# A change to a kernel

A Trainium2 kernel in Tile. Each change is traced through the code before it is run; then its result is given, and at the end why.

## The inputs

From the reference program:

~~~python
D_MODEL = 1024
BATCH = 1
SEQ = 512
DEPTH = 2
CHUNK = 64
Q_BLOCK = 128
N_A_LAYERS = DEPTH // 2
N_B_LAYERS = DEPTH - N_A_LAYERS
SSM_GROUP = 16
N_GROUPS = D_MODEL // SSM_GROUP
SSM_STATE = 64
HEAD_DIM = 64
N_HEADS = D_MODEL // HEAD_DIM
D_FF = 2816
CONV_W = 3
EPS = 1e-6
DT_MIN = 1e-3
DT_MAX = 1e-1
N_B_LAYERS_2 = DEPTH // 2
N_A_LAYERS_2 = DEPTH - N_B_LAYERS_2
SSM_EXPAND = 2
SSM_D_INNER = SSM_EXPAND * D_MODEL
SSM_HEAD_DIM = 64
SSM_HEADS = SSM_D_INNER // SSM_HEAD_DIM
SSM_GROUPS = 8
SSM_HEADS_PER_GROUP = SSM_HEADS // SSM_GROUPS
SSM_STATE_2 = 128
SSM_CONV = 4
SSM_CONV_DIM = SSM_D_INNER + 2 * SSM_GROUPS * SSM_STATE_2
SSM_IN_DIM = 2 * SSM_D_INNER + 2 * SSM_GROUPS * SSM_STATE_2 + SSM_HEADS
SSD_CHUNK = CHUNK
DIFF_HEAD_DIM = 64
DIFF_V_DIM = 2 * DIFF_HEAD_DIM
DIFF_HEADS = D_MODEL // DIFF_V_DIM
DIFF_WIDTH = DIFF_HEADS * DIFF_V_DIM
KV_DIM = DIFF_HEADS * 2 * DIFF_HEAD_DIM + DIFF_WIDTH
ALIBI_MAX_EXP = 8.0
EPS_2 = 1e-5
def setup_inputs(seed=0):
    out = dict(first_inputs(seed))
    for name, value in second_inputs(seed + 1).items():
        if name != "x":
            out[name + "_2"] = value
    return out
def setup_inputs(seed=0):
    import zlib
    import numpy as np
    out = dict(_drawn_inputs(seed))
    spreads = {}
    factors = {'a_norm': 4.833,
     'a_lam_re': 8.0,
     'kv_norm': 4.156,
     'k_norm': 8.0,
     'b_norm': 8.0,
     'b_q_norm': 8.0,
     'ffn_conv_b': 3.42,
     'a_conv_b_2': 6.801,
     'a_d_skip_2': 3.691,
     'kv_norm_g_2': 4.271,
     'b_norm_g_2': 4.195,
     'b_lambda_2': 8.0,
     'b_sub_g_2': 7.287}
    for name, (base, spread) in spreads.items():
        noise = np.random.default_rng([zlib.crc32(name.encode()), seed]).standard_normal(out[name].shape)
        drawn = base * np.exp(spread * noise) if base else spread * noise
        out[name] = __import__('jax').numpy.asarray(drawn.astype(out[name].dtype))
    for name, factor in factors.items():
        out[name] = (out[name] * factor).astype(out[name].dtype)
    return out
~~~

## The kernel

This version passes the check below. Parts that the changes do not touch are left out, as marked.

~~~python
import math
from contextlib import ExitStack
import numpy as np
import concourse.bass as bass
import concourse.tile as tile
from concourse import mybir
F32 = mybir.dt.float32
F32R = mybir.dt.float32r
BF16 = mybir.dt.bfloat16
I32 = mybir.dt.int32
AF = mybir.ActivationFunctionType
ALU = mybir.AluOpType
AX = mybir.AxisListType
PSUM = bass.MemoryType.PSUM
P = 128
T = 512
D = 1024
KD = D // P
# ... lines 19 to 21 left out
EPS2 = 1e-5
# ... lines 23 to 25 left out
def weave(main, side):
# ... lines 27 to 35 left out
    if main is not None:
        for _ in main:
            pass
def run(gen):
    for _ in gen:
        pass
class Net:
    def __init__(self, ctx, tc, a, out):
# ... lines 44 to 48 left out
        self.xp = pool("xs", 1)
        self.wraw = pool("wraw", 3)
        self.whl = pool("whl", 4)
        self.small = pool("small", 4)
# ... lines 53 to 59 left out
        self.slot, self.due = 0, {}
        self.pending = []
        self.h, self.xh, self.xl = [None] * 8, [None] * 8, [None] * 8
# ... lines 63 to 66 left out
    def consts(self):
        nc = self.nc
        c = self.load("cst", [P, P + 1])
        self.ident = c[:, 0:P]
        self.sgn = c[:, P : P + 1]
        self.ones = self.const.tile([P, P], F32, name="ones")
        nc.gpsimd.memset(self.ones, 1.0)
    def ps(self, name):
        return self.psp.tile([P, 512], F32, tag="ps", name=name)
    def wput(self, src, kk, n, gain=None, pool=False):
# ... lines 77 to 82 left out
        self.wseq.append(load)
# ... lines 84 to 88 left out
    def wgate(self):
        self.wseq.append(None)
# ... lines 91 to 102 left out
    def wfetch(self, into=None, eng=None):
        while len(self.wloads) < 2 and self.wpos < len(self.wseq):
# ... lines 105 to 109 left out
            self.wloads.append(self.wseq[self.wpos]())
            self.wpos += 1
        if self.wloads:
            self.wready.append(self.wloads.pop(0)(into, eng))
        return bool(self.wloads)
    def wget(self, n=1, ahead=3):
# ... lines 116 to 118 left out
        for _ in range(n):
# ... lines 120 to 124 left out
    def mm3(self, ps, pairs, first=True, last=True):
        nc = self.nc
        n = len(pairs)
        for i, (lh, ll, rh, rl) in enumerate(pairs):
            nc.tensor.matmul(ps, lh, rh, start=first and i == 0, stop=False)
            nc.tensor.matmul(ps, lh, rl, start=False, stop=False)
            nc.tensor.matmul(ps, ll, rh, start=False, stop=last and i == n - 1)
# ... lines 132 to 136 left out
    def at(self, n, f):
        self.due.setdefault(max(n, self.slot), []).append(f)
# ... lines 139 to 142 left out
    def g_tr(self, w, name, done, c0=0, xs=None, ps=None, ks=None, last=True):
# ... lines 144 to 147 left out
        xh, xl = xs or (self.xh, self.xl)
        for q in range(0, len(ks), 2):
            part = ks[q : q + 2]
            self.mm3(ps, [(w[k][0][:, c0 : c0 + P], w[k][1][:, c0 : c0 + P], xh[k], xl[k]) for k in part],
                     first and q == 0, last and q + 2 >= len(ks))
# ... lines 153 to 157 left out
    def g_nat(self, w, done, n=256, lag=0):
        tiles = []
        for i in range(4):
            tiles.append(self.ps(f"nat{i}")[:, 0:n])
            ts = slice(i * P, (i + 1) * P)
            self.mm3(tiles[i], [(self.xh[k][:, ts], self.xl[k][:, ts], *w[k]) for k in range(8)])
# ... lines 164 to 169 left out
    def tr_tile(self, w, name, c0=0, xs=None):
        r = []
        run(self.g_tr(w, name, r.append, c0, xs))
# ... lines 173 to 179 left out
    def out_tiles(self, pool, n):
        if n < 4:
            return (pool.tile([P, T], F32R, tag=f"oh{n}", name="oh"), pool.tile([P, T], F32R, tag=f"ol{n}", name="ol"))
        return (self.xp.tile([P, T], F32R, tag=f"xh{n}", name="oh"), self.xp.tile([P, T], F32R, tag=f"xl{n}", name="ol"))
# ... lines 184 to 188 left out
        xs = ([t[0] for t in outs[o : o + n]], [t[1] for t in outs[o : o + n]])
# ... lines 190 to 194 left out
    def g_out_early(self, outs, held, o=4, n=2):
        xs = ([t[0] for t in outs[o : o + n]], [t[1] for t in outs[o : o + n]])
        for q in range(2):
            w = self.wget(ahead=1)
            for r in range(2):
                ps = yield from self.g_tr(w, "po", None, r * P, xs, None, range(n), False)
                held.append((w, ps))
    def out_last(self, outs, held, post, o=4, n=2):
        xs = ([t[0] for t in outs[o : o + 4]], [t[1] for t in outs[o : o + 4]])
# ... lines 204 to 232 left out
    def rsqrt(self, m, n, tag, out=None):
        y = self.small.tile([P, n], F32, tag=f"rsy{n}", name=f"y_{tag}")
        t = self.small.tile([P, n], F32, tag=f"rst{n}", name=f"t_{tag}")
# ... lines 236 to 240 left out
    def square(self, j, perm=False, eng=None):
# ... lines 242 to 244 left out
        if j == 0:
            self.ssq = self.rp.tile([P, T], F32, tag="ssq", name="ssq")
            nc.scalar.activation(out=v(self.ssq), in_=h, func=AF.Square)
        else:
            sq = self.rp.tile([P, T], F32, tag=f"sq{j % 2}", name="sq")
            nc.scalar.activation(out=v(sq), in_=h, func=AF.Square)
            (eng or (nc.vector if j == 7 else nc.gpsimd)).tensor_tensor(out=self.ssq, in0=self.ssq, in1=sq, op=ALU.add)
    def split_x(self, j, gain=None, perm=False):
        nc = self.nc
        hi = self.xp.tile([P, T], F32R, tag=f"xh{j}", name=f"xh{j}")
        lo = self.xp.tile([P, T], F32R, tag=f"xl{j}", name=f"xl{j}")
        self.xh[j], self.xl[j] = hi, lo
# ... lines 257 to 263 left out
        else:
            g = gain[:, j : j + 1]
            nc.scalar.mul(out=hi, in_=h, mul=g)
            nc.vector.scalar_tensor_tensor(out=lo, in0=h, scalar=g, in1=hi.bitcast(F32),
                                           op0=ALU.mult, op1=ALU.subtract)
    def stats_rows(self, eps):
        nc = self.nc
        ps = self.ps("ps_ssq")
        for i in range(4):
            nc.tensor.matmul(ps[:, i : i + 1], self.ssq[:, i * P : (i + 1) * P], self.ones[:, 0:1],
                             start=True, stop=True)
        m = self.small.tile([P, 4], F32, tag="ms", name="ms")
        nc.vector.tensor_scalar(out=m, in0=ps[:, 0:4], scalar1=1.0 / D, scalar2=eps, op0=ALU.mult, op1=ALU.add)
        self.rsqrt(m, 4, "n", self.rn)
        nc.vector.tensor_scalar(out=self.rn2, in0=self.rn, scalar1=0.5, scalar2=None, op0=ALU.mult)
    def stats_bcast(self):
        nc = self.nc
        dg = self.rp.tile([P, 4, P], F32, tag="sq0", name="diag")
        nc.vector.tensor_tensor(out=dg, in0=self.ident.unsqueeze(1).to_broadcast([P, 4, P]),
                                in1=self.rn.unsqueeze(2).to_broadcast([P, 4, P]), op=ALU.mult)
        pb = self.ps("pb")
        nc.tensor.matmul(pb, self.ones, dg.rearrange("p i t -> p (i t)"), start=True, stop=True)
        nc.vector.tensor_copy(self.rb, pb)
    def stats(self, eps, bcast=True, skip=None):
        self.rn = self.small.tile([P, 4], F32, tag="rn", name="rn")
        self.rn2 = self.small.tile([P, 4], F32, tag="rn2", name="rn2")
        todo = [lambda: self.stats_rows(eps)]
        if bcast:
            self.rb = self.rp.tile([P, T], F32, tag="rb", name="rb")
            todo.append(self.stats_bcast)
# ... lines 294 to 307 left out
    def pair_inputs(self, pool, tmp, k, gain):
# ... lines 309 to 314 left out
        nc.scalar.mul(out=r, in_=x[:, R], mul=g0)
# ... lines 316 to 338 left out
    def ffn_body(self, i, gain, post, wk, ap, wc):
        nc, tc, at = self.nc, self.tc, self.at
# ... lines 341 to 346 left out
        parts = [[] for _ in range(6)]
        weights = [{} for _ in range(NF)]
# ... lines 349 to 353 left out
        def mul(e, o, x, y):
            e.tensor_tensor(out=o, in0=x, in1=y, op=ALU.mult)
# ... lines 356 to 394 left out
        def act(f, b, gp, scaled, val):
            gc = []
            def tap0():
                gc.append(wk.tile([P, T], F32, tag="gc", name="gc"))
# ... lines 399 to 404 left out
            def product():
                mul(v, gc[0], gc[0], self.rb)
                mul(v, gc[0], gc[0], val())
            def high():
                h_, l_ = (ap.tile([P, T], F32R, tag=t, name=t) for t in ("ah", "al"))
                parts[f // 4].append((h_, l_))
# ... lines 411 to 427 left out
        def pair(f):
# ... lines 429 to 442 left out
            act(f, b, lambda: gp, lambda: mul(v, gp[:, 2:], gp[:, 2:], self.rb), lambda: val)
# ... lines 444 to 454 left out
        x11, x21, x22 = ([(self.xh[k][:, c], self.xl[k][:, c]) for k in range(k0, k0 + 4)]
# ... lines 456 to 462 left out
        def scaled():
            first.append(padded())
            mul(v, first[0][:, 2:], pg, self.rb)
        act(0, base[0], lambda: first[0], scaled, lambda: pv)
        E = mybir.EngineType
        with tc.manual_schedule(engines={E.PE, E.DVE, E.Activation, E.Pool}):
            for f in range(1, NF):
                base.append(self.slot)
# ... lines 471 to 485 left out
        xs = tuple([t[r] for t in parts[5]] for r in range(2))
# ... lines 487 to 527 left out
    def s5_setup(self, wa, wk, par, start, mid):
# ... lines 529 to 546 left out
        c2 = float(np.float32(np.round((2 * math.pi - c1) * 2**23) / 2**23))
        c2 = float(np.uint32(np.float32(2 * math.pi - c1).view(np.uint32) & np.uint32(0xFFFFF000)).view(np.float32))
# ... lines 549 to 598 left out
        for x, n in ((er, "erh"), (ei, "eih")):
# ... lines 600 to 604 left out
            eh.append(y)
        er, ei = eh
        ph = []
        for n in range(8):
# ... lines 609 to 615 left out
            if n >= 2:
                ph.append((fr, fi))
# ... lines 618 to 656 left out
    def s5_u12(self, wk, b, t):
        t["u12"] = tuple(self.s5tmp.tile([P, 4, 8, 8], F32, tag=f"u{n}", name="u") for n in range(2))
        _, as_, bc_, bs = self.s5_phases(b)
# ... lines 660 to 674 left out
    def s5_phase(self, wk, b, t):
        ch = wk.tile([P, 2, 4, 8, 8], F32, tag="ch", name="ch")
        ac, _, bc_, bs = self.s5_phases(b)
# ... lines 678 to 690 left out
    def s5_turn(self, t):
# ... lines 692 to 694 left out
        for q in range(2):
            pt = self.ps("pt_v")
            for g in range(4):
                nc.tensor.transpose(pt[:, g * P : (g + 1) * P],
                                    vt[:, 4 * q + g].rearrange("p s h -> p (s h)"), self.ident)
# ... lines 700 to 710 left out
    def s5_lt(self, b, t):
# ... lines 712 to 715 left out
        nc.gpsimd.tensor_tensor(out=dd, in0=self.ident[0:16, 0:16].unsqueeze(1).to_broadcast([16, 8, 16]),
# ... lines 717 to 722 left out
    def s5_u(self, wk, b, t, n1):
# ... lines 724 to 726 left out
        for q in range(2):
            pu = self.ps("pu")
            for g in range(4):
                nc.tensor.transpose(pu[0:64, P * g : P * g + P],
                                    n1[:, 8 * (b % 4) + 4 * q + g].rearrange("c i h -> c (i h)"), self.ident)
# ... lines 732 to 734 left out
    def s5_swap(self, wk, src, name):
        nc = self.nc
        o = self.s5late.tile([P, 512], F32, tag="sw", name=name)
        for r in range(2):
            nc.scalar.mul(out=o[64 * r : 64 * r + 64], in_=src[64 - 64 * r : 128 - 64 * r], mul=1.0 - 2.0 * r)
# ... lines 740 to 768 left out
    def s5_y(self, t):
# ... lines 770 to 772 left out
        for q in range(2):
            py = self.ps("py")
            t["py"].append(py)
# ... lines 776 to 786 left out
    def s5_z(self, wk, b, t):
# ... lines 788 to 790 left out
        for s in range(8):
            nc.tensor.transpose(pz[:, 64 * s : 64 * s + 64], n2[:, s].rearrange("c g h -> c (g h)"),
                                self.ident[0:64, 0:64])
        t["ge"] = ge = self.s5late.tile([P, T], F32, tag="rr", name="ge")
        nc.scalar.activation(out=ge, in_=pz, func=AF.Gelu_apprx_tanh)
        hi = self.xp.tile([P, T], F32R, tag=f"xh{b}", name=f"gh{b}")
        lo = self.xp.tile([P, T], F32R, tag=f"xl{b}", name=f"gl{b}")
# ... lines 798 to 808 left out
    def s5(self, gain, post):
        nc, tc = self.nc, self.tc
        with tc.tile_pool(name="s5a", bufs=1) as wa, tc.tile_pool(name="s5n", bufs=2) as wn, \
                tc.tile_pool(name="s5b", bufs=2) as wk, tc.tile_pool(name="s5g", bufs=3) as self.s5big, \
                tc.tile_pool(name="s5t", bufs=1) as self.s5tmp:
            with tc.tile_pool(name="s5s", bufs=1) as ws:
# ... lines 815 to 821 left out
                def mid():
                    w = self.wget(2)
                    for i in range(4):
                        first.append(self.ps(f"nat{i}")[:, 0:256])
                        ts = slice(i * P, (i + 1) * P)
                        self.mm3(first[i], [(self.xh[k][:, ts], self.xl[k][:, ts], *w[k]) for k in range(8)])
                self.s5_setup(wa, ws, self.s5_par, start, mid)
            self.s5l = []
            for i in range(2):
                lt = wa.tile([P, 8, P], F32, name=f"lt{i}")
                nc.gpsimd.memset(lt, 0.0)
                self.s5l.append(lt)
            with tc.tile_pool(name="s5l", bufs=1) as self.s5late:
                self.s5_body(wk, wn, first, post)
    def s5_body(self, wk, wn, first, post):
# ... lines 837 to 839 left out
        def evac(c):
            return lambda i, ps: nc.scalar.mul(out=n1[c // 2][:, 16 * (c % 2) : 16 * (c % 2) + 16, i, :],
                                               in_=ps.rearrange("c (g h) -> c g h", g=16), mul=self.rn[:, i : i + 1])
        t = [{} for _ in range(10)]
        held = []
        def hold(into=None, eng=None):
            if not self.wready:
                self.wfetch(into, eng)
            held.append([self.wget(ahead=0), None, 0])
# ... lines 849 to 857 left out
        run(self.g_nat(self.wget(2), lambda i, ps: first.append(ps)))
# ... lines 859 to 971 left out
    def sb_heads(self, wk, nat, p, name, gain):
        nc = self.nc
        ps = self.ps(f"pt_{name}")
        for i in range(4):
            nc.tensor.transpose(ps[:, i * P : (i + 1) * P], nat[:, i, p * P : (p + 1) * P], self.ident)
        return self.stack(wk, name, lambda o, p: nc.scalar.mul(out=o, in_=ps[p], mul=gain[p]),
# ... lines 978 to 988 left out
    def sb_weights_of(self, wk, ps, segs):
# ... lines 990 to 996 left out
        for off, n in segs:
            nc.vector.tensor_tensor_scan(out=r[:, off : off + n][:, ::-1],
                                         data0=self.ones[:, 0:1].to_broadcast([P, n]),
# ... lines 1000 to 1004 left out
    def sb(self, gains, post):
# ... lines 1006 to 1008 left out
        with tc.tile_pool(name="sbk", bufs=1) as kp, tc.tile_pool(name="sbv", bufs=2) as vp, \
# ... lines 1010 to 1012 left out
            nc.gpsimd.tensor_copy(self.identb, self.ident)
# ... lines 1014 to 1016 left out
            gq8 = self.small.tile([P, 1], F32, tag="gq8", name="gq8")
# ... lines 1018 to 1020 left out
            def proj(u):
# ... lines 1022 to 1028 left out
                for nm in ("k", "q"):
                    x = un[nm] = kp.tile([P, 4, 256], F32, tag=f"{nm}n", name=f"{nm}n")
                    ss = self.small.tile([P, 16], F32, tag=f"ss_{nm}", name=f"ss_{nm}")
                    def evac(i, ps, x=x, ss=ss):
                        nc.scalar.mul(out=x[:, i], in_=ps, mul=self.rn[:, i : i + 1])
                        if i % 2:
                            while todo:
                                todo.pop(0)()
                            todo.append(self.head_square(op, x, ss, i // 2))
                    yield from steps(self.g_nat(self.wget(2), evac, lag=2 if u == 0 and nm == "k" else 0))
                    todo.append(lambda x=x, ss=ss, nm=nm: self.head_norm(x, ss, EPS1, nm))
                un["v"] = vv = vp.tile([P, 4, 4, 2, 64], F32R, tag="v", name="v")
                def evac(i, ps):
                    x = ps.rearrange("p (h d) -> p h d", h=4)
                    nc.scalar.mul(out=vv[:, i, :, 0], in_=x, mul=self.rn[:, i : i + 1])
                    nc.vector.scalar_tensor_tensor(out=vv[:, i, :, 1], in0=x, scalar=self.rn[:, i : i + 1],
# ... lines 1045 to 1056 left out
            def rows(u, p, hh, st):
# ... lines 1058 to 1064 left out
                w.append(t[:, P:])
                ps = self.ps("z3")
                self.sb_scores(ps, 0, q, k, hh, 3)
                w.append(self.sb_weights_of(wk, ps, ((0, 512),)))
            def turn(st):
                wT = st["wT"] = {}
                def tr(ps, off, hh, s):
                    for i in range(s, 4):
                        nc.tensor.transpose(ps[:, off + (i - s) * P : off + (i - s + 1) * P],
                                            st[hh][i][:, s * P : (s + 1) * P], self.ident)
                def fin(ps, nm, where):
                    h_ = (op if nm == "c" else wk).tile([P, 512], F32R, tag=f"wh{nm}", name="wh")
                    l_ = (op if nm == "c" else wk).tile([P, 512], F32R, tag=f"wl{nm}", name="wl")
                    nc.scalar.copy(h_, ps)
                    nc.vector.tensor_tensor(out=l_, in0=ps, in1=h_.bitcast(F32), op=ALU.subtract)
                    for hh, s, o in where:
                        n = (4 - s) * P
                        wT[hh, s] = (h_[:, o : o + n], l_[:, o : o + n])
                psc = self.ps("wtc")
                for hh in range(2):
                    ps = self.ps("wta")
                    tr(ps, 0, hh, 0)
                    fin(ps, "a", ((hh, 0, 0),))
                    ps = self.ps("wtb")
                    tr(ps, 0, hh, 1)
                    tr(ps, 3 * P, hh, 3)
                    fin(ps, "b", ((hh, 1, 0), (hh, 3, 3 * P)))
                    tr(psc, 256 * hh, hh, 2)
                fin(psc, "c", ((0, 2, 0), (1, 2, 256)))
            def values(u, p, st):
# ... lines 1095 to 1110 left out
                outs.append((oh, ol))
            def side():
                st = [{} for _ in range(8)]
                for n in range(9):
# ... lines 1115 to 1123 left out
                    if n > 0:
                        turn(st[n - 1])
# ... lines 1126 to 1171 left out
    def mamba(self, post):
        nc, tc = self.nc, self.tc
        v, g_ = nc.vector, nc.gpsimd
        with tc.tile_pool(name="mbc", bufs=1) as wc, tc.tile_pool(name="mbw", bufs=2) as wk, \
# ... lines 1176 to 1187 left out
            self.mm3(pd[0:32, :], [(*w[k], self.xh[k], self.xl[k]) for k in range(8)])
# ... lines 1189 to 1196 left out
            def decays_in():
                ps = self.ps("p_dtt")
                for i in range(4):
                    nc.tensor.transpose(ps[:, 32 * i : 32 * i + 32], dT[:, i * P : (i + 1) * P], self.ident[0:32, 0:32])
                z = wk.tile([P, 4, 32], F32, tag="at", name="dt_z")
                for i in range(4):
                    v.scalar_tensor_tensor(out=z[:, i], in0=ps[:, 32 * i : 32 * i + 32], scalar=self.rn[:, i : i + 1],
# ... lines 1204 to 1215 left out
            def decays_of():
                ps = self.ps("p_dec")
                for c in range(4):
                    for n, m in enumerate((tri[:, P:], triu, self.ones)):
# ... lines 1220 to 1225 left out
            def proj(g):
# ... lines 1227 to 1232 left out
                def evac_z(i, ps):
                    r2 = self.rn2[:, i : i + 1]
                    th = wk.tile([P, 256], F32, tag="zt", name="zt")
                    nc.scalar.activation(out=th, in_=ps, func=AF.Tanh, scale=r2)
                    nc.scalar.mul(out=sz[:, i], in_=ps, mul=r2)
# ... lines 1238 to 1240 left out
            def inside(g, c):
# ... lines 1242 to 1245 left out
                at = wk.tile([P, 2, 4, P], F32R, tag="at", name="at")
# ... lines 1247 to 1249 left out
                nc.tensor.transpose(pt[:, P : 2 * P], gr["xs0"][:, cs], self.ident)
                nc.tensor.transpose(pt[:, 2 * P : 3 * P], gr["xs1"][:, cs], self.ident)
                nc.tensor.transpose(pt[:, 0:P], bT[:, cs], self.ident)
# ... lines 1253 to 1274 left out
            def step(g, c):
# ... lines 1276 to 1278 left out
                if c == 0:
                    gr["u"] = wk.tile([P, 4, 256], F32, tag="u", name="u")
                    gr["ss"] = self.small.tile([P, 4], F32, tag="mbss", name="mbss")
# ... lines 1282 to 1312 left out
            def norm(g):
                gr = groups[g]
                ss, u = gr["ss"], gr["u"]
                v.tensor_scalar(out=ss, in0=ss, scalar1=1.0 / 256, scalar2=EPS2, op0=ALU.mult, op1=ALU.add)
                rs = self.rsqrt(ss, 4, "mb")
                for c in range(4):
                    nc.scalar.mul(out=u[:, c], in_=u[:, c], mul=rs[:, c : c + 1])
            def output(g):
                for r in range(2):
                    pt = self.ps("p_yT")
                    for c in range(4):
                        nc.tensor.transpose(pt[:, c * P : (c + 1) * P], groups[g]["u"][:, c, r * P : (r + 1) * P], self.ident)
                    n = 2 * g + r
                    gg = gng[:, n : n + 1]
                    pool, th, tl = (yp, f"yh{n % 8}", f"yl{n % 8}") if g < 6 else (self.xp, f"xh{n - 12}", f"xl{n - 12}")
                    h_ = pool.tile([P, T], F32R, tag=th, name="yh")
                    l_ = pool.tile([P, T], F32R, tag=tl, name="yl")
                    nc.scalar.mul(out=h_, in_=pt, mul=gg)
                    v.scalar_tensor_tensor(out=l_, in0=pt, scalar=gg, in1=h_.bitcast(F32), op0=ALU.mult, op1=ALU.subtract)
                    outs.append((h_, l_))
# ... lines 1333 to 1393 left out
    def diff(self, gains, post):
# ... lines 1395 to 1397 left out
        with tc.tile_pool(name="dfc", bufs=1) as wc, tc.tile_pool(name="dfk", bufs=2) as kp, \
# ... lines 1399 to 1416 left out
            def proj(u):
# ... lines 1418 to 1421 left out
                def g_heads(nm, scale):
                    def done(ps):
                        t = sp.tile([P, T], F32, tag="s", name="kq")
                        v.scalar_tensor_tensor(out=t, in0=ps, scalar=scale, in1=self.rb, op0=ALU.mult, op1=ALU.mult)
                        heads[nm].append(self.stack(kq, nm, lambda o, p: nc.scalar.copy(o, t[p]),
                                                    lambda o, p, h: g_.tensor_tensor(out=o, in0=t[p], in1=h.bitcast(F32),
                                                                                     op=ALU.subtract)))
                    for _ in range(2):
                        yield from self.g_tr(self.wget(), f"p_{nm}", done)
                def evac_v(i, ps):
                    x = ps.rearrange("p (h e) -> p h e", h=2)
                    nc.scalar.mul(out=vv[:, i, :, 0], in_=x, mul=self.rn[:, i : i + 1])
                    v.scalar_tensor_tensor(out=vv[:, i, :, 1], in0=x, scalar=self.rn[:, i : i + 1],
                                           in1=vv[:, i, :, 0].bitcast(F32), op0=ALU.mult, op1=ALU.subtract)
                def evac_g(i, ps):
                    th = sp.tile([P, 256], F32, tag="s", name="th")
                    nc.scalar.activation(out=th, in_=ps, func=AF.Tanh, scale=self.rn2[:, i : i + 1])
                    nc.scalar.mul(out=sg[:, i], in_=ps, mul=self.rn2[:, i : i + 1])
# ... lines 1440 to 1447 left out
            def scores(u, hl, st):
# ... lines 1449 to 1451 left out
                nc.scalar.mul(out=bias, in_=dist, mul=2.0 ** -(2 * u + hl + 1))
                st["rs"] = sm.tile([P, 4], F32, tag="rs", name="rs")
                st["w"] = [None] * 4
                for i in range(4):
# ... lines 1456 to 1459 left out
                    for r in range(2):
# ... lines 1461 to 1468 left out
                        es.append(s)
# ... lines 1470 to 1474 left out
                    v.reciprocal(out=iv, in_=sums)
                    cc = sm.tile([P, 1], F32, tag="cc", name="cc")
                    v.tensor_tensor(out=cc, in0=iv[:, 1:2], in1=nlam, op=ALU.mult)
                    v.tensor_tensor(out=cc, in0=cc, in1=sums[:, 0:1], op=ALU.mult)
                    v.tensor_copy(st["rs"][:, i : i + 1], iv[:, 0:1])
                    w = wc.tile([P, n], F32, tag=f"w{i}", name=f"w{i}")
                    v.scalar_tensor_tensor(out=w, in0=es[1][:, 0:n], scalar=cc, in1=es[0][:, 0:n],
                                           op0=ALU.mult, op1=ALU.add)
                    st["w"][i] = w
                    yield
            def weights(st):
                st["wT"] = wT = {}
                for nm, parts in (("a", ((0, 0),)), ("b", ((1, 0), (3, 3 * P))), ("c", ((2, 0),))):
                    ps = self.ps("wt")
                    tot = 0
                    for s, off in parts:
                        for i in range(s, 4):
                            nc.tensor.transpose(ps[:, off + (i - s) * P : off + (i - s + 1) * P],
                                                st["w"][i][:, s * P : (s + 1) * P], self.ident)
                        tot += (4 - s) * P
                    h_ = wc.tile([P, tot], F32R, tag=f"wh{nm}", name="wh")
                    l_ = wc.tile([P, tot], F32R, tag=f"wl{nm}", name="wl")
                    nc.scalar.copy(h_, ps[:, 0:tot])
                    v.tensor_tensor(out=l_, in0=ps[:, 0:tot], in1=h_.bitcast(F32), op=ALU.subtract)
                    for s, off in parts:
                        wT[s] = (h_[:, off : off + (4 - s) * P], l_[:, off : off + (4 - s) * P])
            def values(u, hl, st):
                _, vv, sg = units[u]
                cols = slice(hl * P, hl * P + P)
                st["on"] = on = wk.tile([P, 4, P], F32, tag="on", name="on")
                ss = sm.tile([P, 4], F32, tag="ss", name="ss")
                sq = wc.tile([P, P], F32, tag="sq", name="sq")
                rs = st["rs"]
                for i in range(4):
                    if i % 2 == 0:
                        po = self.ps("po")
                    o = po[:, i % 2 * 256 : i % 2 * 256 + 256]
                    for s in range(i + 1):
                        for r in range(2):
                            nc.tensor.matmul(o, st["wT"][s][r][:, (i - s) * P : (i - s + 1) * P],
                                             vv[:, s, hl].rearrange("p a e -> p (a e)"),
                                             start=(s, r) == (0, 0), stop=(s, r) == (i, 1))
                    nc.scalar.copy(on[:, i], o[:, 0:P])
                    v.tensor_tensor(out=on[:, i], in0=on[:, i], in1=o[:, P:], op=ALU.add)
                    nc.scalar.activation(out=sq, in_=on[:, i], func=AF.Square, scale=rs[:, i : i + 1],
                                         accum_out=ss[:, i : i + 1])
                v.tensor_scalar(out=ss, in0=ss, scalar1=1.0 / P, scalar2=EPS2, op0=ALU.mult, op1=ALU.add)
                y = self.rsqrt(ss, 4, "df")
                v.tensor_tensor(out=y, in0=y, in1=rs, op=ALU.mult)
                e = v if (u, hl) == (3, 1) else g_
                e.tensor_tensor(out=on, in0=on, in1=sg[:, :, cols], op=ALU.mult)
                e.tensor_tensor(out=on, in0=on, in1=y.unsqueeze(2).to_broadcast([P, 4, P]), op=ALU.mult)
            def output(u, hl, st):
                pt = self.ps("p_oT")
                for i in range(4):
                    nc.tensor.transpose(pt[:, i * P : (i + 1) * P], st["on"][:, i], self.ident)
                h_, l_ = self.out_tiles(wc, 2 * u + hl)
                nc.scalar.mul(out=h_, in_=pt, mul=gsub)
                v.scalar_tensor_tensor(out=l_, in0=pt, scalar=gsub, in1=h_.bitcast(F32), op0=ALU.mult, op1=ALU.subtract)
                outs.append((h_, l_))
            def side():
                st = [{} for _ in range(8)]
                for n in range(10):
                    sc = scores(n // 2, n % 2, st[n]) if n < 8 else iter(())
                    for i in range(4):
                        next(sc, None)
                        if i == 1 and 1 <= n < 9:
                            weights(st[n - 1])
                        if i == 3 and 1 <= n < 9:
                            values((n - 1) // 2, (n - 1) % 2, st[n - 1])
                        if i == 2 and n >= 2:
                            output((n - 2) // 2, n % 2, st[n - 2])
                        yield Net.SH[min(n, 6)]
            def main():
                for u in range(1, 4):
                    yield from proj(u)
                yield from self.g_out(outs)
                yield from self.g_out(outs, 4, 2)
            run(proj(0))
            weave(main(), side())
# ... lines 1555 to 1579 stand in the diff
    def pairs(w, n):
        return f(w.reshape(8, P, 2, n, P).transpose(3, 2, 1, 0, 4)).reshape(n, 2, P, 1024)
    def pair_tiles(w):
        return tiles(w, P).reshape(-1, 2, P, 1024)
    def tiles(w, c=256):
        k, n = w.shape[0] // P, w.shape[1] // c
        return f(w.reshape(k, P, n, c).transpose(2, 1, 0, 3)).reshape(n, P, k * c)
    def col(g):
        return f(g.reshape(-1, P).T)
    e = np.arange(P)
    r["cst"] = f(np.concatenate([np.eye(P), np.where(e < 64, 1.0, -1.0)[:, None]], 1).astype(np.float32))
    r["sb_mask"] = np.where(e[None, :] >= e[:, None], NEG, 0.0).astype(np.float32)
    r["mb_tri"] = np.concatenate([e[:, None] <= e[None, :], e[:, None] > e[None, :]], 1).astype(np.float32)
    s = np.arange(T)
    dist = -np.abs((384 + e)[:, None] - s[None, :]).astype(np.float32)
    r["df_dist"] = np.where((s // 64)[None, :] <= ((384 + e) // 64)[:, None], dist, -1.0e32).astype(np.float32)
    r["xT"] = f(i["x"][0].T)
    two = lambda w: np.concatenate([w, w], 0)
    r["s5_norm"] = col(i["a_norm"][0])
    r["s5_win"] = tiles(i["a_w_in"][0])
    r["s5_glu"] = pairs(i["a_w_glu"][0], 8)
    r["s5_par"] = f(np.concatenate([two(i["a_lam_re"][0].T), two(i["a_lam_im"][0].T),
                                    np.broadcast_to(i["a_log_dt"][0], (P, 64))], 1))
    r["s5_d"] = f(i["a_d"][0].reshape(64, 16).T)
    br, bi = (i[n][0].transpose(1, 0, 2) for n in ("a_b_re", "a_b_im"))
    cr, ci = (i[n][0].transpose(2, 0, 1) for n in ("a_c_re", "a_c_im"))
    bc = np.stack([np.concatenate(v, 0) for v in ((br, bi), (bi, br), (cr, ci), (ci, cr))], 1)
    r["s5_bc"] = f(bc.reshape(P, 4, 8, 8, 16).transpose(2, 0, 1, 3, 4))
    r["ffn_up"] = np.stack([pairs(w, NF) for w in i["ffn_w_up"]])
    def dn(w):
        out = []
        for k in range(0, NF, 4):
            kk = min(4, NF - k)
            x = w[k * P : (k + kk) * P].reshape(kk, P, kk, 1024 // kk).transpose(2, 1, 0, 3)
            out.append(f(x).reshape(kk, P, 1024))
        return np.concatenate(out)
    r["ffn_dn"] = np.stack([dn(w) for w in i["ffn_w_down"]])
    for l in range(2):
        r[f"ffn_norm{l}"] = col(i["ffn_norm"][l])
        r[f"ffn_cw{l}"] = f(i["ffn_conv_w"][l].reshape(3, NF, P).transpose(2, 1, 0))
        r[f"ffn_cb{l}"] = col(i["ffn_conv_b"][l])
    r["sb_wkv"] = tiles(i["w_kv"])
    r["sb_wq"] = tiles(i["b_w_q"][0])
    parts = lambda w: f(w.reshape(-1, 4, P, 4, 256).transpose(0, 3, 2, 1, 4)).reshape(-1, 4, P, 1024)
    pieces = lambda w: np.concatenate([parts(w[:512])[0], f(w[512:].reshape(2, 2, P, 2, 512).transpose(0, 3, 2, 1, 4))
                                       .reshape(4, P, 1024)])
    r["sb_wo"] = pieces(i["b_w_o"][0])
    r["sb_gains"] = f(np.concatenate([col(i["kv_norm"]), col(i["b_norm"][0]),
                                      two(i["k_norm"][:, None]), two(i["b_q_norm"][0][:, None])], 1))
    w = i["a_w_in_2"][0]
    r["mb_norm"] = col(i["a_norm_g_2"][0])
    r["mb_z"] = tiles(w[:, 0:2048])
    r["mb_x"] = pair_tiles(w[:, 2048:4096])
    r["mb_bc"] = pairs(w[:, 4096:6144], 8)
    r["mb_dt"] = tiles(w[:, 6144:6176], 32)
    cw = i["a_conv_w_2"][0].reshape(4, 32, P).transpose(2, 1, 0)
    r["mb_conv"] = f(np.concatenate([cw, i["a_conv_b_2"][0].reshape(32, P).T[:, :, None]], 2))
    r["mb_rows"] = f(np.concatenate([np.broadcast_to(i[n][0], (P, 32)) for n in ("a_dt_bias_2", "a_a_log_2", "a_d_skip_2")], 1))
    r["mb_gnorm"] = col(i["a_gate_norm_g_2"][0])
    r["mb_wout"] = parts(i["a_w_out_2"][0])
    for n, w in (("k", i["w_kv_2"]), ("q", i["b_w_in_2"][0])):
        r[f"df_w{n}"] = pair_tiles(w[:, :1024])
        r[f"df_w{'vg'[n == 'q']}"] = tiles(w[:, 1024:])
    r["df_gains"] = f(np.concatenate([col(i["kv_norm_g_2"]), col(i["b_norm_g_2"][0]), i["b_sub_g_2"][0][:, None],
                                      col(i["final_norm_g_2"])], 1))
# ... lines 1645 to 1651 stand in the diff
        g5 = n.load("s5_norm", [P, 8])
        n.s5_inputs()
        f0 = n.load("ffn_norm0", [P, 8])
        f1 = n.load("ffn_norm1", [P, 8])
        sg = n.load("sb_gains", [P, 18])
        mg = n.load("mb_norm", [P, 8])
        dg = n.load("df_gains", [P, 25])
        n.ffn_weights(0)
        n.sb_weights(sg)
        n.ffn_weights(1)
        n.mb_weights()
        n.df_weights(dg)
        n.s5(g5, n.post(f0))
        n.stats(EPS1, skip=2)
        n.ffn(0, f0, n.post(None))
        n.stats(EPS1, bcast=False, skip=1)
        n.sb(sg, n.post(f1))
        n.stats(EPS1, skip=2)
        n.ffn(1, f1, n.post(mg))
        n.stats(EPS2, skip=0)
        n.mamba(n.post(None))
        n.stats(EPS2, skip=1)
        n.diff(dg, n.post_last(dg))
        n.final()
def kernel(**inputs):
    import concourse.bacc as bacc
    from concourse.bass_utils import run_bass_kernel_spmd
    arrays = prep({k: np.asarray(v) for k, v in inputs.items()})
    nc = bacc.Bacc("TRN2", target_bir_lowering=False, num_devices=1)
    a = {k: nc.dram_tensor(f"in_{k}", v.shape, mybir.dt.from_np(v.dtype), kind="ExternalInput").ap()
         for k, v in arrays.items()}
    out = nc.dram_tensor("out_0", _OUT, F32, kind="ExternalOutput").ap()
# ... lines 1684 to 1687 stand in the diff
~~~

## The check

Each version is built for the chip and then run in the instruction-level simulator with its race detector on. The run must end, and the outputs must be finite and agree with the reference within bounds. A version can fail by a data race, a semaphore race, a deadlock, NaN or inf, wrong values, a read of memory that it has not written, or a refusal by the build. The simulator fills memory that was never written with NaN and refuses most reads of bytes that still belong to an earlier tile. Tile gives a tile its slot at its first write; tiles of one tag take their slots in the order in which the code first writes them, while other ready work may be reordered; a deadlock over slots is found when the kernel is built.

## Change 1, to the kernel above

~~~diff
--- before.py
+++ after.py
@@ -1555,25 +1555,42 @@
             self.table("natural_log_exp_and_others")
             run(self.g_out(outs, 6, 2, post))
     def post_last(self, gains):
+        self.turned = []
+        def turn(j):
+            if j % 4 == 0:
+                self.turned.append([self.ps("fin") for _ in range(4)])
+            for i in range(4):
+                self.nc.tensor.transpose(self.turned[j // 4][i][:, j % 4 * P : j % 4 * P + P],
+                                         self.xh[j][:, i * P : (i + 1) * P], self.ident)
         def f(j):
             self.square(j, eng=self.nc.vector)
             self.xh[j] = self.xp.tile([P, T], F32, tag=f"xl{j}", name="fin")
             self.nc.scalar.mul(out=self.xh[j], in_=self.h[j], mul=gains[:, 17 + j : 18 + j])
+            if 2 <= j < 6:
+                turn(j - 2)
+            self.last = lambda: [turn(n) for n in range(4, 8)]
         return f
     def final(self):
         nc = self.nc
         v = nc.vector
         ps = self.ps("ps_fin")
-        nc.tensor.matmul(ps, self.ones, self.ssq, start=True, stop=True)
-        m, y, t = (self.xp.tile([P, T], F32, tag=f"xh{i}", name="fin") for i in range(3))
-        v.tensor_scalar(out=m, in0=ps, scalar1=1.0 / D, scalar2=EPS2, op0=ALU.mult, op1=ALU.add)
+        for i in range(4):
+            nc.tensor.matmul(ps[:, i : i + 1], self.ssq[:, i * P : (i + 1) * P], self.ones[:, 0:1],
+                             start=True, stop=True)
+        m, y, t = (self.small.tile([P, 4], F32, tag=n, name=n) for n in ("ms", "rn", "rn2"))
+        v.tensor_scalar(out=m, in0=ps[:, 0:4], scalar1=1.0 / D, scalar2=EPS2, op0=ALU.mult, op1=ALU.add)
         nc.scalar.activation(out=y, in_=m, func=AF.Ln)
         nc.scalar.activation(out=y, in_=y, func=AF.Exp, scale=-0.5)
         self.newton(y, t, m, y)
-        for j in range(8):
-            e = nc.gpsimd if j in (2, 5) else v
-            e.tensor_tensor(out=self.xh[j], in0=self.xh[j], in1=y, op=ALU.mult)
-            nc.sync.dma_start(out=self.out[j * P : (j + 1) * P, :], in_=self.xh[j])
+        self.last()
+        for n in range(2):
+            for i in range(4):
+                o = self.xp.tile([P, T], F32, tag=f"xh{4 * n + i}", name="o")
+                if i % 2:
+                    nc.scalar.mul(out=o, in_=self.turned[n][i], mul=y[:, i : i + 1])
+                else:
+                    v.tensor_scalar(out=o, in0=self.turned[n][i], scalar1=y[:, i : i + 1], scalar2=None, op0=ALU.mult)
+                nc.sync.dma_start(out=self.out[i * P : (i + 1) * P, n * 512 : n * 512 + 512], in_=o)
 def prep(i):
     f = np.ascontiguousarray
     r = {}
@@ -1645,7 +1662,7 @@
     r["df_lam"] = f(np.broadcast_to(i["b_lambda_2"][0].reshape(1, 256), (P, 256)))
     r["df_wout"] = pieces(i["b_w_out_2"][0])
     return {k: np.ascontiguousarray(v) for k, v in r.items()}
-_OUT = (D, T)
+_OUT = (T, D)
 def build(tc, a, out):
     with ExitStack() as ctx:
         n = Net(ctx, tc, a, out)
@@ -1684,4 +1701,4 @@
     with tile.TileContext(nc) as tc:
         build(tc, a, out)
     r = run_bass_kernel_spmd(nc, [{f"in_{k}": v for k, v in arrays.items()}], core_ids=[0])
-    return np.ascontiguousarray(r.results[0]["out_0"].T)[None]
+    return np.ascontiguousarray(r.results[0]["out_0"])[None]
~~~

### Trace

1. Hunks in order.
 - `post_last`: adds `self.turned`, a nested `turn(j)` that takes four `self.ps("fin")` tiles (tag "ps", one bank each) when `j % 4 == 0` and issues four PE transposes, calls it for j-2 in 0..3 from `f`, and sets `self.last`, which covers 4..7.
 - `final`, statistics: one [P,512] matmul becomes four 1-column matmuls into `ps[:, i:i+1]`; m, y, t become [P,4] tiles in `small` under "ms", "rn", "rn2".
 - `final`, output: the in-place multiply and DMA of `xh[j]` go; eight `o` tiles (tags xh0..xh7) are filled from PSUM with a per-partition scale and stored.
 - `_OUT` becomes (T, D); the host drops its `.T`.

2. Index mapping of the transposes. `self.xh[j]` is [128 features, 512 tokens]. For j=0, i=0, columns 0:128 go to `turned[0][0][:, 0:128]`: partition = token 0..127, column = feature 0..127. For j=2, i=3, tokens 384..511 go to `turned[0][3][:, 256:384]`. For j=7, i=3, `turned[1][3][:, 384:512]` receives features 896..1023. The store puts `turned[n][i]` at `out[i*128:(i+1)*128, n*512:n*512+512]`; for n=1, i=3 that is rows 384..511, columns 512..1023. Features 512+384 to 1023 are exactly the last block. The host result is (512,1024)[None], the shape and orientation the old `.T` gave.

3. Are scale and gain on the right axes? The gain `gains[:, 17 + j : 18 + j]` is per feature and is applied before the transpose, with features on partitions. The rstd is per token. `matmul(ps[:, i:i+1], ssq[:, i*P:(i+1)*P], ones[:, 0:1])` computes lhsT.T @ rhs, so partition m holds the sum over the 128 partitions of `ssq[:, i*128+m]`. The square sum itself was accumulated over j. Hence `y[:, i:i+1]` is the rstd of tokens i*128.., the partitions of `turned[n][i]`. Axes agree.

4. Accumulate flags in the shared bank of `ps_fin`: do four `start=True` matmuls spoil one another? The Trainium skill's PSUM page says `first_mm` clears bits over the bank and quadrants, not data. Each column is one single matmul with stop=True, so nothing is added later to a column whose bit was cleared. The four transposes landing in one fin bank are also single writes to disjoint columns 0:128, 128:256, 256:384, 384:512. The data stay.

5. Operand legality. The transposes take an F32 SBUF slice and the F32 `ident`, with F32 PSUM output at 128 columns. All four column blocks of each fin tile get written before the output multiply reads [P,512]: `turn(0..3)` fill set 0, `turn(4..7)` fill set 1. `nc.scalar.mul` with a [P,1] AP and `v.tensor_scalar` with `scalar1` as a [P,1] AP have one PSUM tensor input and an F32 SBUF output. GpSimd, which had j 2 and 5 before, now gets no PSUM operand. The DMA source is SBUF `o`, not PSUM. Legal throughout.

6. Who writes `xh[j]` before `turn` reads? In `f(2)`, `turn(0)` reads `self.xh[0]`, set by `f(0)` to the "fin" tile of tag xl0 and written by `nc.scalar.mul`. In `f(5)`, `turn(3)` reads the tile of `f(3)`. In `final`, `turn(4)`..`turn(7)` follow `f(7)`. This needs `f` called in rising j; the body of `g_out` is left out, but `square` creates `self.ssq` only at `j == 0` and adds thereafter, so j=0 must come first, and the adds need the tile. The call site `run(self.g_out(outs, 6, 2, post))` finishes before `n.final()`. `self.last` exists by then.

7. Do the fin tiles in xl tags collide with `outs`? Pool "xs" has bufs 1. `out_tiles` puts outs 4..7 into xh4..xh7 and xl4..xl7; outs 0..3 sit in the caller's pool. `f(6)` writes xl6 only once `outs[6]` is released, which means after the j=7 matmuls. Would an early transpose of xh[6] or xh[7] sit on PE before those matmuls? The condition `2 <= j < 6` stops at `turn(3)`, so the early transposes touch only xl0..xl3, which no out tile holds. xl6 and xl7 are read by PE only in `self.last()`, after all j=7 matmuls. No PE cycle.

8. PSUM slots: can four banks held from j=2 to `final` block later tiles? The pool's `bufs` is in lines left out. The four set-0 tiles live until y exists, and y needs po for j=3..7 and `ps_fin`. Under allocation from a free pool, set 0 takes 4 banks; each following po is freed by its evacuation into h, so the remaining banks serve po3..po7 and `ps_fin`.

9. A sharper form of that question: would a strict ring hand po7 the slot of `turned[0][0]`? Set 0 is followed by po3, po4, po5, po6, po7; in a ring of eight po7 would wait on a reader that waits on po7. Slots are allocated from a free pool, not in ring order, and the printed `g_out_early` keeps four tiles in `held` while other "ps" tiles come and go. So the ring reading does not apply.

10. Set 1 in `final`. Order of first writes: `ps_fin`, then fin 4..7. Set 0 has 4, set 1 wants 4, `ps_fin` makes a ninth. `ps_fin` is last read by `v.tensor_scalar(out=m, in0=ps[:, 0:4]...)`, which depends only on the four small matmuls ahead of the transposes on PE. It is freed without any set-1 write. With even fewer banks, set 0's readers need only y and set 0, and free their banks without waiting on set 1. No slot cycle follows.

11. Output tiles xh0..xh7, bufs 1. `turned[1]` uses xh4..xh7, whose `outs` readers are the finished `g_out` matmuls; xh0..xh3 were projection inputs. `self.xh[j]` points to xl tags by then, so `o` never overwrites a fin tile awaiting its transpose. Each tag is used once here, so no DMA has to release one.

12. The [P,4] tiles and `newton`. "ms", "rn" and "rn2" are existing [P,4] F32 tags in `small`, bufs 4. `newton` is left out; the call keeps its argument order and only the free size shrinks to 4. Ln then Exp use the set loaded by `self.table("natural_log_exp_and_others")`, and the ACT page places identity in every set, so the added `nc.scalar.mul` needs no other set.

13. Bank conflicts. PE writes set-1 banks while ACT or DVE may read set 0: different banks. Odd i goes to ACT, even i to DVE, so no bank has two readers. Tile orders any same-bank pair of engines within a tile.

14. Weighing. No fault was found in indices, operands, initialization or ordering. The riskiest new access is the long hold of `turned[0]` across po3..po7, closed by free-pool slots and by `if 2 <= j < 6`, which leaves set 1 to `final`. The residual risk is the unseen `psp` size and `g_out`. The forecast is that the version will pass.

Verdict before the run: it passes the check (chance of passing: 88 in 100).

### Result

The version passed the check.

## Why change 1 passed

A near version deadlocked:

~~~text
DeadlockException: Deadlock detected!
Tile po_22292 (needed by I-22293, InstMatmult from kernel.py::129) is waiting for a slot of tag 'ps' of pool 'ps' (bufs=8); all of that tag's slots are held by fin_22212, fin_22213, fin_22214, fin_22215, fin_22284, fin_22285, fin_22286, fin_22287.
Tile fin_22282 (needed by I-22283, InstActivation from kernel.py::1568) is waiting for a slot of tag 'xl6' of pool 'xs' (bufs=1); all of that tag's slots are held by ol_21992.
If the tiles on a line above must be live at the same time, raise bufs= for their tag or give some of them another tag.
  line 1702, in kernel: with tile.TileContext(nc) as tc:
~~~

From that version to this one:

~~~diff
--- before.py
+++ after.py
@@ -1567,8 +1567,7 @@
             self.xh[j] = self.xp.tile([P, T], F32, tag=f"xl{j}", name="fin")
             self.nc.scalar.mul(out=self.xh[j], in_=self.h[j], mul=gains[:, 17 + j : 18 + j])
-            if j >= 2:
+            if 2 <= j < 6:
                 turn(j - 2)
-            if j == 7:
-                self.last = lambda: [turn(n) for n in (6, 7)]
+            self.last = lambda: [turn(n) for n in range(4, 8)]
         return f
     def final(self):
~~~

The place most likely to break was the second set of four "fin" banks in tag "ps", which has 8 slots by the message. One `turn` with `j % 4 == 0` takes four slots, and a set is freed only after the output multiplies, which need `y`, hence `ps_fin` and `self.ssq` including j=7.

The near version ran `turn(j - 2)` for every j from 2, so `turn(4)` came inside `f(6)`. The message shows the outcome: fin_22212 to fin_22215 and fin_22284 to fin_22287 hold all eight slots, and po_22292, likely the product for j=7, has none. Set 0 waits for `y`, which needs that product. The second line shows the fin tile for xl6 waiting on ol_21992, an `outs` tile likely still to be read by the same product.

The passing version closes this with `if 2 <= j < 6` and `self.last = lambda: [turn(n) for n in range(4, 8)]`. Set 1 is first written in `final`, after the `ps_fin` matmuls. While the remaining po tiles run, only four slots are held, leaving four. `ps_fin` frees its slot without any set-1 write. The deciding rule, that a tile waits while every slot of its tag is held, comes from the message.

On a chip. No chip run of this version is shown, and a pass in the simulator leaves that open.

The trace in hindsight. Steps 8 to 10 decided it: they follow the four held banks past po3 to po7 and `ps_fin`, and place set 1 after both. The recount agrees: 4 + 4 + 1 is nine tiles against eight slots, with `ps_fin` released first.

Step 6 rested on the left-out body of `g_out` for rising j; its `ssq` argument shows only that j=0 is first. Step 8 left the slot count open, and step 9 rested free-pool slots on the printed `g_out_early`, which does not show which slot a later tile gets. The message gives bufs=8, and its list of holders fits step 9. The run settles those doubts for the simulator. The message also bears out step 7's claim that xl6 waits for an `outs` tile.

To carry over. When a change holds PSUM tiles of a shared tag across a later loop trip, count the held slots at each later first write of that tag, and check whether the holders' release depends on the tile that waits.
